# A change to a kernel

A Trainium2 kernel in raw Bass. Each change is traced through the code before it is run; then its result is given, and at the end why.

## The inputs

From the reference program:

~~~python
D_MODEL = 1024
BATCH = 1
SEQ = 128
DEPTH = 2
DEC_BATCH = 1
DEC_SEQ = 256
PAST_LEN = 128
GRID_W = 64
N_MIXERS = 2
N_MLSTM_LAYERS = (DEPTH + 1) // 2
N_ATTN_LAYERS = DEPTH // 2
EPS = 1e-6
M_HEADS = 4
M_DQK = D_MODEL // (2 * M_HEADS)
M_DV = D_MODEL // M_HEADS
M_CHUNK = 128
M_CONV_W = 3
M_QK_DIM = 2 * M_HEADS * M_DQK
M_V_DIM = M_HEADS * M_DV
M_IN_DIM = M_QK_DIM + M_V_DIM + M_V_DIM + 4 * M_HEADS
M_F_BIAS_LO = 3.0
M_F_BIAS_HI = 6.0
A_HEADS = 16
A_KV_HEADS = 4
A_HEAD_DIM = D_MODEL // A_HEADS
A_ROPE_AXIS = A_HEAD_DIM // 2
ROPE_THETA = 10000.0
Q_BLOCK = 128
A_QKV_DIM = (A_HEADS + 2 * A_KV_HEADS) * A_HEAD_DIM
P_HEADS = 8
P_NKEYS = 128
P_NEXPERTS = P_NKEYS * P_NKEYS
P_DKEY = 256
P_TOPK = 16
P_TOKEN_BLOCK = 128
kernel_name = 'hybrid_mlstm_gqa_peer_diffusion_step'
~~~

The reference program's inputs, by name, type and shape:

~~~text
x_prompt: float32 [1, 128, 1024]
x_sample: float32 [1, 256, 1024]
state_mlstm_C: float32 [1, 1, 2, 4, 128, 256]
state_mlstm_n: float32 [1, 1, 2, 4, 128]
state_mlstm_m: float32 [1, 1, 2, 4]
cache_attn_k: float32 [1, 1, 4, 128, 64]
cache_attn_v: float32 [1, 1, 4, 128, 64]
c: float32 [1, 1024]
c_ctx: float32 [1024]
ada_w: float32 [2, 1024, 6144]
ada_b: float32 [2, 6144]
norm_g: float32 [2, 2, 1024]
final_g: float32 [1024]
mlstm_w_in: float32 [1, 1024, 3088]
mlstm_conv_w: float32 [1, 3, 1024]
mlstm_conv_b: float32 [1, 1024]
mlstm_gate_b: float32 [1, 16]
mlstm_head_g: float32 [1, 1024]
mlstm_w_out: float32 [1, 1024, 1024]
attn_w_qkv: float32 [1, 1024, 1536]
attn_q_g: float32 [1, 64]
attn_k_g: float32 [1, 64]
attn_w_out: float32 [1, 1024, 1024]
peer_w_q: float32 [2, 1024, 2048]
peer_subkeys: float32 [2, 8, 2, 128, 128]
peer_u: float32 [2, 16384, 1024]
peer_v: float32 [2, 16384, 1024]
~~~

## The kernel

This version passes the check below. Parts that the changes do not touch are left out, as marked.

~~~python
import concourse.bass as bass
from concourse import mybir
from contextlib import ExitStack
import numpy as np
F32 = mybir.dt.float32
U32 = mybir.dt.uint32
ALU = mybir.AluOpType
ACT = mybir.ActivationFunctionType
AX = mybir.AxisListType
P = 128
D = 1024
KC = D // P
EPS = 1e-6
DEPTH = 2
MH, DQK, DV = 4, 128, 256
KSCALE = DQK ** -0.5
AH, AKV, HD = 16, 4, 64
ASCALE = HD ** -0.5
QKV = (AH + 2 * AKV) * HD
PH, NKEYS, TOPK = 8, 128, 16
NSETS = 2 * PH
EXPERTS = NKEYS * NKEYS
SLOTS = PH * TOPK
GS = 2
GROUPS = SLOTS // GS
QUARTERS = 4
QH = PH // QUARTERS
RING = 6
WC = 256
WRING = 3
BANKS = 6
NEG = -1.0e30
SIDE_PLACES = [(0, 1, 3, 4, 5), (1, 3, 5), (1, 3, 5), (0, 1, 3, 4, 5), (1, 3, 5), (1, 3, 5)]
BLOCKS = {"P": [0], "S": [1, 2]}
COND = [0, 1, 1]
SMALL, _at = {}, 0
for _name, _n in [("ident", P), ("ones", P), ("tri", 2 * P), ("mask", 2 * P), ("iota", TOPK), ("pick", 2),
                  ("cos", 2 * 32), ("sin", 2 * 32), ("cond", 2 * KC), ("ada_b", DEPTH * 48),
                  ("norm_g", DEPTH * 2 * KC), ("final_g", KC), ("head_g", KC), ("conv_w", 3 * KC),
                  ("conv_b", KC), ("gate_b", 16), ("q_g", HD), ("k_g", HD), ("m0", 8), ("w_gate", KC * 16)]:
    SMALL[_name] = (_at, _n)
    _at += _n
NSMALL = _at
def plan():
    def norm(l, w, g):
        for b in BLOCKS[g]:
            yield ("NORM", l, w, b)
            yield ("NT", l, w, b)
    def mlstm(g):
# ... lines 50 to 67 left out
    def attention(g):
        nb = len(BLOCKS[g])
        yield from norm(1, 0, g)
        yield from (("AQKV", g, h) for h in range(3))
        if g == "S":
            yield ("AC", g)
        yield from (("AN", g, b) for b in range(nb))
        yield from (("AT", g, b) for b in range(nb))
        yield from (("AS", g, b, kv) for b in range(nb) for kv in range(AKV))
        yield ("T2", 1, g)
        yield from (("OUT", 1, g, h) for h in range(2))
    def choice(l, g, b, quarters, queries):
        for q in quarters:
            if queries:
                yield ("PQ", l, g, q)
            yield from ((k, l, g, b, q) for k in ("PS", "PT", "PC", "PG"))
    def cost(s):
        both = "S" in s
        return {"MLQK": 13, "MLV": 13, "MLO": 13, "OUT": 13, "PQ": 13, "AQKV": 13, "AS": 11, "MOD": 10}.get(s[0], 0) / (2 - both) \
            or {"MLA": 8, "MLG": 8, "MLN": 10, "PS": 4, "PC": 5, "PG": 7, "PT": 5, "AN": 15, "CONV": 6, "NT": 4}.get(s[0], 6)
# ... lines 88 to 103 left out
    def between(steps, extra):
        for s in steps:
            if s in extra:
                yield extra[s]
            yield s
# ... lines 109 to 131 left out
PLAN = list(plan())
FIRST_SCORES = ("PS", 0, "P", 0, 0)
# ... lines 134 to 186 left out
MOD_ROWS, MOD_COLUMNS = (0, 1, 3, 5), (2, 4, 6, 7)
def weight_tiles(s, A):
    k = s[0]
    def cols(w, first, n, per):
        return [(w[first + j], per * (j + 1) - 1) for j in range(n)]
    if k == "MOD":
# ... lines 193 to 209 left out
def weight_loads(A):
    loads, turns, free_at, tiles = [], {}, {}, 0
    last_early = PLAN.index(("PS", 0, "P", 0, QUARTERS - 1))
    for i, s in enumerate(PLAN):
        for src, last in weight_tiles(s, A):
            n = len(loads)
            place = n % (WRING + RING * GS) if i <= last_early else n % WRING
            turns[place] = turns.get(place, 0) + 1
            loads.append((src, place, turns[place], free_at.get(place, 0)))
            free_at[place] = tiles + last + 1
        tiles += len(psum_tiles(s))
    return loads, free_at
ACT_ENDS = ("INIT", "CONV")
IDLE = {"P": ("INIT", "NORM", "CONV", "MLN", "PT", "PC", "PG", "AN", "FIN", "YOUT"), "A": ("PT", "PC", "OUT", "FIN"),
        "D": ("INIT", "MLQK", "PQ", "AQKV", "T2", "AC", "GATE", "FG")}
def dve_ends(s):
    return s[0] in ("MLV", "MLG", "MLB", "MLN", "MLO", "OUT", "PT", "PC", "PG", "AN", "FIN", "YOUT", "NORM") \
        or (s[0] == "MOD" and s[2] in (1, 4))
def needed(i, who):
    s = PLAN[i]
    def after(*kinds):
        return max(j for j in range(i) if PLAN[j][0] in kinds) + 1
# ... lines 232 to 246 left out
def has_side(order, ring):
    return ring in SIDE_PLACES[order]
def side_sums(n):
    return sum(has_side(g // GROUPS, g % RING) for g in range(n))
def trunk(nc, A, O):
    ctx = ExitStack()
    with ctx:
        def sb(name, shape, dt=F32):
            return ctx.enter_context(nc.sbuf_tensor(name, shape, dt))
        def sem(name):
            return ctx.enter_context(nc.semaphore(name))
# ... lines 258 to 262 left out
        small = sb("small", [P, NSMALL])
        diag = sb("diag", [P, RING * GS, P])
        eidx = sb("eidx", [P, 3, SLOTS], U32)
        gate = sb("gate", [P, 3, SLOTS])
        act_in = sb("act_in", [P, RING, GS])
        act_out = sb("act_out", [P, RING, GS])
        wv = sb("wv", [P, RING, GS])
        cs = sb("cs", [P, KC, 32])
        side = sb("side", [P, D])
        modT = sb("modT", [P, DEPTH, 48, 2])
        gain = sb("gain", [P, DEPTH, 2, KC, 2])
        mod_rows = sb("mod_rows", [P, 2, WC])
        st = sb("st", [P, 256])
        ARENA = 8220
        arena = sb("arena", [P, ARENA])
        def cst(name):
            a, n = SMALL[name]
            return small[:, a:a + n]
        ident, ones = cst("ident"), cst("ones")
        tri = cst("tri").rearrange("p (d n) -> p d n", d=2)
        mask = cst("mask").rearrange("p (d n) -> p d n", d=2)
        norm_g = cst("norm_g").rearrange("p (l w k) -> p l w k", l=DEPTH, w=2)
        ada_b = cst("ada_b").rearrange("p (l n) -> p l n", l=DEPTH)
        conv_w = cst("conv_w").rearrange("p (f j) -> p f j", j=3)
        w_gate = cst("w_gate").rearrange("p (k n) -> p k n", k=KC)
        def area(at, *shape):
            n = 1
            for v in shape:
                n *= v
            assert at + n <= ARENA, (at, shape)
            a = arena[:, at:at + n]
            if len(shape) == 2:
                a = a.rearrange("p (a b) -> p a b", b=shape[1])
            if len(shape) == 3:
                a = a.rearrange("p (a b c) -> p a b c", b=shape[1], c=shape[2])
            return a, at + n
        xn, at = area(0, D)
        raw, _ = area(at, KC, 2 * P + 2)
        hm, _ = area(at, 2, D)
        at += KC * (2 * P + 2)
        cv, at = area(at, KC, 2 * P)
        va, at = area(at, 2, MH, DV + 1)
        Cst, at = area(at, MH, DV + 1)
        W = xn[:, 0:512].rearrange("p (h n) -> p h n", n=P)
        WT = xn[:, 512:1024].rearrange("p (h n) -> p h n", n=P)
# ... lines 308 to 311 left out
        def normed(s):
            return xb[:, 1, :] if s[1:3] == (0, 0) and s[3] > 0 else xn
        qkv, at = area(D, 2, QKV)
        qTa, at = area(at, AH // 2, 2 * P)
        kTa, at = area(at, AKV, 3 * P)
        kdup, at = area(at, AKV, 2, HD)
# ... lines 318 to 321 left out
        qTp, at = area(D, NSETS, 2 * P)
        sc, at = area(at, NSETS, NKEYS)
        cand, at = area(at, PH // 2, TOPK * TOPK)
        top1 = Nflat[:, 0:256].rearrange("p (s k) -> p s k", k=TOPK)
        i1f = Nflat[:, 256:512].rearrange("p (s k) -> p s k", k=TOPK)
        topc = Nflat[:, 512:640].rearrange("p (s k) -> p s k", k=TOPK)
        pij = Nflat[:, 640:896].rearrange("p (a s) -> p a s", a=2)
        i1u = xn[:, 0:256].bitcast(U32).rearrange("p (s k) -> p s k", k=TOPK)
        posu = xn[:, 256:384].bitcast(U32).rearrange("p (s k) -> p s k", k=TOPK)
        piju = xn[:, 384:640].bitcast(U32).rearrange("p (a s) -> p a s", a=2)
        e12 = xn[:, 640:896].rearrange("p (a s) -> p a s", a=2)
        def cols(a, n):
            return st[:, a:a + n]
        ssq, ms, sd, rstd = (cols(i * 20, 20) for i in range(4))
        ig = cols(80, 16).rearrange("p (b d h) -> p b d h", b=2, d=2)
        nlf = cols(96, 16).rearrange("p (b d h) -> p b d h", b=2, d=2)
        bt = cols(112, 32).rearrange("p (b n) -> p b n", b=2)
        rcol = cols(144, 16).rearrange("p (b d h) -> p b d h", b=2, d=2)
        mst = cols(160, 8).rearrange("p (d h) -> p d h", d=2)
        rall, rmx, nMp = cols(168, 4), cols(172, 4), cols(176, 4)
        t12, ae = cols(180, 8), cols(188, 8)
        dww, dw = cols(196, 8), cols(204, 8)
        den, rden = cols(212, 4), cols(216, 4)
        mpp = cols(220, 4)
        smx, nsmx, rsum, rrs = cols(224, 4), cols(228, 4), cols(232, 4), cols(236, 4)
        gsum, grec = cols(240, 8), cols(248, 8)
        gtmp = xn[:, 0:128].rearrange("p (a n) -> p a n", a=4)
        gates_all = gtmp[:, 0].rearrange("p (b n) -> p b n", b=2)
        acc = ctx.enter_context(nc.psum_tensor("acc", [P, D], F32))
        banks = [ctx.enter_context(nc.psum_tensor(f"bank{i}", [P, 512], F32)) for i in range(BANKS)]
        inputs_in = sem("inputs_in")
        w_in = [sem(f"weights_in{i}") for i in range(WRING + RING * GS)]
        loads, last_use = weight_loads(A)
        rows_in = [sem(f"rows_in{i}") for i in range(RING * GS)]
        tile_full = sem("tile_full")
        act_freed, dve_freed = sem("act_emptied_tile"), sem("dve_emptied_tile")
        freed = {"A": act_freed, "D": dve_freed}
        act_step, dve_step = sem("act_step"), sem("dve_step")
        act_chain, dve_chain = sem("act_chain"), sem("dve_chain")
# ... lines 361 to 366 left out
        tops, top_exp, experts_chosen = sem("tops"), sem("top_exp"), sem("experts_chosen")
# ... lines 368 to 382 left out
            def begin(i):
                place["first"] = before[i][0]
                s = PLAN[i]
                if s[0] in (*IDLE[who], "GROUPS") or (s[0] == "PS" and who == "A" and s[4]):
                    return 0, 0, 0, 0, 0
                counts = before[needed(i, who)]
                return (0, counts[1], 0, 0, 0) if s[0] == "PS" and who == "P" else counts
            def tile(j):
                return banks[(place["first"] + j) % BANKS]
            def full(j):
                return place["first"] + j + 1
            def by(j):
                return freed[owner[place["first"] + j][0]]
            def emptied(j):
                return owner[place["first"] + j][1]
            def next_of(sem, k=1):
                key = id(sem)
                seen[key] = seen.get(key, 0) + k
                return seen[key]
            def one():
                place["chain"] += 1
                return 1
            def noted():
                return place["chain"]
            return begin, tile, full, by, emptied, next_of, one, noted
        def weight_place(i):
            return wt[:, i, :] if i < WRING else rows[:, i - WRING, :]
        def tok(b):
            return slice(b * P, (b + 1) * P)
        GORDER = [(0, 0), (0, 1), (0, 2), (1, 0), (1, 1), (1, 2)]
# ... lines 413 to 416 left out
            def straight(g0, g1):
                for g in range(g0, g1):
                    n = base + g
                    body(order, n, g * GS, n % RING, n // RING, g)
# ... lines 421 to 436 left out
        def _(sp):
            sp.dma_start(small[:], A["small"]).then_inc(inputs_in, 16)
            sp.dma_start(x[:, 0, :], A["x_prompt"][0]).then_inc(inputs_in, 16)
            sp.dma_start(x[:, 1:3, :], A["x_sample"][0].rearrange("(b p) n -> p b n", p=P)).then_inc(inputs_in, 16)
            for src, place, turn, free in loads:
                if free:
                    sp.wait_ge(tile_full, free)
                sp.dma_start(weight_place(place)[:, 0:src.shape[1]], src).then_inc(w_in[place], 16)
        @block.gpsimd
        def _(pool):
            for n, (l, b) in enumerate(GORDER):
                for g in range(n * GROUPS, (n + 1) * GROUPS):
                    if g % (GROUPS // QUARTERS) == 0:
                        pool.wait_ge(experts_chosen, g // (GROUPS // QUARTERS) + 1)
                    if g >= RING:
                        pool.wait_ge(summed, g - RING + 1)
# ... lines 453 to 465 left out
            begin, tile, full, by, emptied, next_of, one, noted = places("P")
            used = [0]
            def open_tile(j):
                if full(j) > BANKS:
                    pe.wait_ge(by(j - BANKS), emptied(j - BANKS))
                return tile(j)
            def mm(out, lhsT, rhs, start, stop):
                return nc.tensor.matmul(out, lhsT, rhs, start=start, stop=stop)
            def weights():
                _, place, turn, _ = loads[used[0]]
                used[0] += 1
                pe.wait_ge(w_in[place], 16 * turn)
                return weight_place(place).rearrange("p (k n) -> p k n", k=KC)
            def product(out, lhs, rhs):
                for k in range(KC):
                    last = mm(out, lhs(k), rhs(k), k == 0, k == KC - 1)
                return last
            def transposes(out, ins):
                for i, a in enumerate(ins):
                    last = nc.tensor.transpose(out[:, i * P:(i + 1) * P], a, ident)
                return last
            def by_token(n_tiles, blocks):
                for j in range(n_tiles):
                    w = weights()
                    for b in range(blocks):
                        t = open_tile(j * blocks + b)
                        product(t[:, 0:WC], lambda k: hT[:, k, tok(b)], lambda k: w[:, k, :]).then_inc(tile_full, 1)
            def by_feature(n_tokens):
                for j in range(2):
                    w = weights()
                    for i in range(2):
                        t = open_tile(2 * j + i)
                        product(t[:, 0:n_tokens], lambda k: w[:, k, i * P:(i + 1) * P],
                                lambda k: hT[:, k, 0:n_tokens]).then_inc(tile_full, 1)
            def on_all_partitions(j, column):
                for i in range(2):
                    t = open_tile(j + i)
                    for k in range(4):
                        last = mm(t[:, k * P:(k + 1) * P], column(4 * i + k).to_broadcast([P, P]), ident, True, True)
                    last.then_inc(tile_full, 1)
            def add_up(order, n, ring, first):
                pe.wait_ge(diags, n + 1)
                for j in range(GS - has_side(order, ring)):
                    r = ring * GS + j
                    for h in range(2):
                        last = nc.tensor.matmul(acc[:, h * 512:(h + 1) * 512], diag[:, r, :],
                                                rows[:, r, D + h * 512:D + (h + 1) * 512],
                                                start=first and j == 0, stop=True, skip_group_check=True)
                last.then_inc(summed, 1)
            def group(order, n, slot, ring, turn, g):
                if g == 2 and n >= GROUPS:
                    pe.wait_ge(sum_read, n // GROUPS)
                if g is None or g >= 2:
                    add_up(order, n - 2, (ring - 2) % RING, g == 2)
            def last_groups(order, n):
                add_up(order, n - 2, (n - 2) % RING, False)
                add_up(order, n - 1, (n - 1) % RING, False)
# ... lines 523 to 648 left out
                    def values(i):
                        pe.wait_ge(by(4 + i), emptied(4 + i))
                        for c in range(nk):
                            v = vc[:, kv, :] if nk == 3 and c == 0 else \
                                qkv[:, c - (nk == 3), (AH + AKV + kv) * HD:(AH + AKV + kv + 1) * HD]
                            last = mm(out[:, i * HD:(i + 1) * HD], pTa[i % 2][:, c * P:(c + 1) * P], v,
                                      c == 0, c == nk - 1)
                        return last
# ... lines 657 to 670 left out
        def _(act):
            begin, tile, full, by, emptied, next_of, one, noted = places("A")
            sent = {"stored": 0, "state_out": 0}
            def f(out, in_, func, **kw):
                return nc.scalar.activation(out, in_, func, **kw)
            def copy_tile(j, out, n=512, view=None):
                act.wait_ge(tile_full, full(j))
                t = tile(j)[:, 0:n]
                f(out, view(t) if view else t, ACT.Copy).then_inc(act_freed, 1)
            def rsqrt_parts(src, out=xn):
                f(out, src, ACT.Square, accum_out=ssq[:, 0:1]).then_inc(squares, 1)
                act.wait_ge(mean_sq, next_of(mean_sq))
                f(sd[:, 0:1], ms[:, 0:1], ACT.Sqrt).then_inc(root, 1)
            def diagonals(order, n, ring):
                act.wait_ge(weighted, n + 1)
                for j in range(GS - has_side(order, ring)):
                    last = f(diag[:, ring * GS + j, :], ident, ACT.Copy, scale=wv[:, ring, j:j + 1])
                last.then_inc(diags, 1)
            def group(order, n, slot, ring, turn, g):
                act.wait_ge(dots, n + 1)
                f(act_out[:, ring, :], act_in[:, ring, :], ACT.Gelu).then_inc(gelus, 1)
                if g != 0:
                    diagonals(order, n - 1, (ring - 1) % RING)
            def last_groups(order, n):
                diagonals(order, n - 1, (n - 1) % RING)
            def store(out, in_):
                act.dma_start(out, in_).then_inc(stored, 16)
                sent["stored"] += 1
            act.wait_ge(inputs_in, 48)
            for n_entry in in_order("A"):
# ... lines 701 to 757 left out
                elif k == "MLG":
                    n = 8 * len(BLOCKS[s[1]])
                    act.wait_ge(abs_gate, next_of(abs_gate))
                    f(gtmp[:, 2, 0:n], gtmp[:, 1, 0:n], ACT.Exp, scale=-1.0).then_inc(act_chain, one())
                    act.wait_ge(act_chain, noted())
                    f(gtmp[:, 3, 0:n], gtmp[:, 2, 0:n], ACT.Ln, bias=1.0).then_inc(soft_gate, 1)
                elif k == "MLA":
                    _, g, d, b = s
# ... lines 766 to 770 left out
                    act.wait_ge(maxima, next_of(maxima))
                    f(ae, t12, ACT.Exp).then_inc(act_chain, one())
                    for h in range(MH):
                        last = f(W[:, h, :], W[:, h, :], ACT.Exp, bias=nMp[:, h:h + 1])
# ... lines 775 to 783 left out
                elif k == "MLC":
                    _, g, d, b = s
                    act.wait_ge(carry_in, next_of(carry_in))
                    f(dw, dww, ACT.Exp).then_inc(carry_exp, 1)
                    if g == "P":
                        act.wait_ge(by(MH), emptied(MH))
# ... lines 790 to 819 left out
                elif k == "PQ":
                    _, l, g, q = s
                    n = P * len(BLOCKS[g])
                    for i in range(4):
                        copy_tile(i, qTp[:, 4 * q + i, 0:n], n)
                elif k == "PS":
                    _, l, g, b, part = s
                    for i in range(2 * (part == 0)):
                        copy_tile(1 + i, xb[:, GORDER.index((l, BLOCKS[g][b])) % 2, i * 512:(i + 1) * 512])
                elif k == "PG":
                    tc = topc[:, s[4] * QH:(s[4] + 1) * QH, :]
                    act.wait_ge(tops, next_of(tops))
                    f(tc, tc, ACT.Exp).then_inc(top_exp, 1)
                elif k == "AQKV":
                    _, g, third = s
                    nb = len(BLOCKS[g])
                    for j in range(2):
                        for b in range(nb):
                            c = (2 * third + j) * WC
                            copy_tile(j * nb + b, qkv[:, b, c:c + WC], WC)
                elif k == "AN":
                    _, g, b = s
                    act.wait_ge(mean_sq, next_of(mean_sq))
                    f(sd[:], ms[:], ACT.Sqrt).then_inc(root, 1)
                    if g == "P":
# ... lines 845 to 858 left out
                    copy_tile(2, kTa[:, :, tok(b + (g == "S"))], 512, lambda t: t.rearrange("p (v n) -> p v n", n=P))
                elif k == "AS":
                    _, g, b, kv = s
                    n = P if g == "P" else 3 * P
                    for i in range(4):
# ... lines 864 to 866 left out
                        f(prA[i][:, 0:n], t[:, 0:n], ACT.Exp, bias=nsmx[:, i:i + 1], scale=ASCALE,
                                   accum_out=rsum[:, i:i + 1]).then_inc(act_freed, 1)
                elif k == "GATE":
                    for i in range(2):
# ... lines 871 to 882 left out
        def _(dve):
            begin, tile, full, by, emptied, next_of, one, noted = places("D")
            V = nc.vector
            def bc(ap, n):
                return ap.unsqueeze(len(ap.shape)).to_broadcast([*ap.shape, n])
            def rsqrt(n, width):
                V.tensor_scalar(ms[:, 0:n], ssq[:, 0:n], 1.0 / width, EPS, ALU.mult, ALU.add).then_inc(mean_sq, 1)
                dve.wait_ge(root, next_of(root))
                V.reciprocal(rstd[:, 0:n], sd[:, 0:n]).then_inc(dve_chain, one())
                dve.wait_ge(dve_chain, noted())
            def top16(vals, idx, srcs):
                sets = range(len(srcs))
                for e in sets:
                    V.max(vals[:, e, 0:8], srcs[e]).then_inc(dve_chain, one())
                dve.wait_ge(dve_chain, noted())
                for e in sets:
                    V.max_index(idx[:, e, 0:8], vals[:, e, 0:8], srcs[e]).then_inc(dve_chain, one())
                dve.wait_ge(dve_chain, noted())
                for e in sets:
                    V.match_replace(srcs[e], vals[:, e, 0:8], srcs[e], NEG).then_inc(dve_chain, one())
                dve.wait_ge(dve_chain, noted())
                for e in sets:
                    V.max(vals[:, e, 8:16], srcs[e]).then_inc(dve_chain, one())
                dve.wait_ge(dve_chain, noted())
                for e in sets:
                    last = V.max_index(idx[:, e, 8:16], vals[:, e, 8:16], srcs[e])
                    if e < len(srcs) - 1:
                        last.then_inc(dve_chain, one())
                last.then_inc(dve_step, 1)
            def weigh(b, n, slot, ring):
                dve.wait_ge(gelus, n + 1)
                g = gate[:, b, slot:slot + GS] if isinstance(slot, int) else gate[:, b, bass.ds(slot, GS)]
                V.tensor_tensor(wv[:, ring, :], act_out[:, ring, :], g, ALU.mult).then_inc(weighted, 1)
            def add_up(n, ring):
                dve.wait_ge(weighted, n + 1)
                V.scalar_tensor_tensor(side[:], rows[:, ring * GS + GS - 1, D:2 * D], wv[:, ring, GS - 1:GS], side[:],
                                       ALU.mult, ALU.add).then_inc(side_summed, 1)
            def group(b, place):
                def body(order, n, slot, ring, turn, g):
# ... lines 922 to 936 left out
            def last_groups(b):
                def body(order, n):
                    weigh(b, n - 1, SLOTS - GS, (n - 1) % RING)
                    if has_side(order, (n - 1) % RING):
                        add_up(n - 1, (n - 1) % RING)
                return body
            V.memset(cs[:], 0.0).then_inc(zeroed, 1)
            dve.wait_ge(inputs_in, 48)
            for n_entry in in_order("D"):
# ... lines 946 to 1068 left out
                elif k == "MLB":
                    _, g, d, b = s
                    for h in range(MH):
# ... lines 1072 to 1077 left out
                        else:
# ... lines 1079 to 1081 left out
                            dve.wait_ge(by(h), emptied(h))
                    V.tensor_scalar(den, Nn[:, :, DV], -1.0, None, ALU.mult).then_inc(dve_chain, one())
                    dve.wait_ge(dve_chain, noted())
                    V.tensor_tensor(den, den, Nn[:, :, DV], ALU.max).then_inc(dve_chain, one())
                    dve.wait_ge(dve_chain, noted())
                    V.tensor_tensor(den, den, ae[:, 4:8], ALU.max).then_inc(dve_chain, one())
                    dve.wait_ge(dve_chain, noted())
                    V.reciprocal(rden, den).then_inc(dve_chain, one())
                    dve.wait_ge(dve_chain, noted())
                    out = hm[:, b, :].rearrange("p (h v) -> p h v", v=DV)
                    if d == 0:
                        V.tensor_tensor(out, Nn[:, :, 0:DV], bc(rden, DV), ALU.mult).then_inc(dve_step, 1)
                    else:
                        V.tensor_tensor(Nn[:, :, 0:DV], Nn[:, :, 0:DV], bc(rden, DV), ALU.mult).then_inc(dve_chain, one())
                        dve.wait_ge(dve_chain, noted())
                        V.tensor_tensor(out, out, Nn[:, :, 0:DV], ALU.add).then_inc(dve_step, 1)
                elif k == "MLC":
                    _, g, d, b = s
                    V.tensor_tensor(mpp, mst[:, d, :], rall, ALU.max).then_inc(dve_chain, one())
                    dve.wait_ge(dve_chain, noted())
                    V.tensor_tensor(dww[:, 0:4], mst[:, d, :], mpp, ALU.subtract).then_inc(dve_chain, one())
                    dve.wait_ge(dve_chain, noted())
                    V.tensor_tensor(dww[:, 4:8], rcol[:, b, d, :], mpp, ALU.subtract).then_inc(carry_in, 1)
                    V.tensor_tensor(mst[:, d, :], mpp, bt[:, b, 8 + 4 * d:12 + 4 * d], ALU.subtract).then_inc(dve_chain, one())
                    dve.wait_ge(dve_chain, noted())
                    dve.wait_ge(carry_exp, next_of(carry_exp))
                    V.tensor_scalar(dw[:, 4:8], dw[:, 4:8], KSCALE, None, ALU.mult).then_inc(dve_chain, one())
                    dve.wait_ge(dve_chain, noted())
                    dve.wait_ge(tile_full, full(0))
                    t = tile(0)
                    V.tensor_tensor(W, t[:].rearrange("p (h n) -> p h n", n=P), bc(dw[:, 4:8], P), ALU.mult).then_inc(dve_freed, 1)
                    if g == "P" and d == 1:
                        dve.wait_ge(state_out, 48)
# ... lines 1115 to 1123 left out
                elif k == "MLN":
                    if s[1] == "P":
                        dve.wait_ge(state_out, 96)
                    for b in range(len(BLOCKS[s[1]])):
                        h4 = hm[:, b, :].rearrange("p (h v) -> p h v", v=DV)
                        V.tensor_tensor(Nn[:, :, 0:DV], h4, h4, ALU.mult).then_inc(dve_chain, one())
                        dve.wait_ge(dve_chain, noted())
                        V.tensor_reduce(ssq[:, 0:MH], Nn[:, :, 0:DV], AX.X, ALU.add).then_inc(dve_chain, one())
                        dve.wait_ge(dve_chain, noted())
                        rsqrt(MH, DV)
# ... lines 1134 to 1167 left out
                elif k == "PS":
                    n = slice(2 * QH * s[4], 2 * QH * (s[4] + 1))
                    dve.wait_ge(tile_full, full(0))
                    V.tensor_copy(sc[:, n, :], tile(0)[:].rearrange("p (e n) -> p e n", n=NKEYS)).then_inc(dve_freed, 1)
                elif k == "PT":
                    q = s[4]
                    n = slice(2 * QH * q, 2 * QH * (q + 1))
                    top16(top1[:, n, :], i1u[:, n, :], [sc[:, e, :] for e in range(n.start, n.stop)])
                elif k == "PC":
                    q = s[4]
                    n = slice(QH * q, QH * (q + 1))
                    t2 = top1.rearrange("p (h a) k -> p h a k", a=2)[:, n]
                    c4 = cand[:, 0:QH, :].rearrange("p h (i j) -> p h i j", j=TOPK)
                    V.tensor_tensor(c4, bc(t2[:, :, 0, :], TOPK),
                                           t2[:, :, 1, :].unsqueeze(2).to_broadcast([P, QH, TOPK, TOPK]), ALU.add).then_inc(dve_chain, one())
                    dve.wait_ge(dve_chain, noted())
                    top16(topc[:, n, :], posu[:, n, :], [cand[:, h, :] for h in range(QH)])
                elif k == "PG":
                    _, l, g, b, part = s
                    blk = BLOCKS[g][b]
                    nh = QH
                    heads = slice(part * nh, (part + 1) * nh)
                    n = slice(part * nh * TOPK, (part + 1) * nh * TOPK)
                    tc = topc[:, heads, :]
                    V.tensor_copy(gsum[:, 0:nh], tc[:, :, 0]).then_inc(dve_chain, one())
                    dve.wait_ge(dve_chain, noted())
                    V.tensor_tensor(tc, tc, bc(gsum[:, 0:nh], TOPK), ALU.subtract).then_inc(tops, 1)
                    pos = posu.rearrange("p h k -> p (h k)")[:, n]
                    V.tensor_scalar(piju[:, 0, n], pos, 4, None, ALU.logical_shift_right).then_inc(dve_chain, one())
                    V.tensor_scalar(piju[:, 1, n], pos, 15, None, ALU.bitwise_and).then_inc(dve_chain, one())
                    keys = i1f[:, 2 * part * nh:2 * (part + 1) * nh, :]
                    V.tensor_copy(keys, i1u[:, 2 * part * nh:2 * (part + 1) * nh, :]).then_inc(dve_chain, one())
                    dve.wait_ge(dve_chain, noted())
                    V.tensor_copy(pij[:, :, n], piju[:, :, n]).then_inc(dve_chain, one())
                    dve.wait_ge(dve_chain, noted())
                    place_of = [cand[:, 0:nh, :].rearrange("p a b -> p (a b)"), sc[:, 2 * part * nh:2 * (part + 1) * nh, :].rearrange("p a b -> p (a b)")]
                    keys = keys.rearrange("p (h a) k -> p h a k", a=2)
                    slots = nh * TOPK
                    for a in range(2):
                        V.tensor_tensor(place_of[a].rearrange("p (s e) -> p s e", e=TOPK), bc(pij[:, a, n], TOPK),
                                             cst("iota").unsqueeze(1).to_broadcast([P, slots, TOPK]), ALU.is_equal).then_inc(dve_chain, one())
                    dve.wait_ge(dve_chain, noted())
                    for a in range(2):
                        hot4 = place_of[a].rearrange("p (h s e) -> p h s e", h=nh, e=TOPK)
                        V.tensor_tensor(hot4, hot4, keys[:, :, a, :].unsqueeze(2).to_broadcast([P, nh, TOPK, TOPK]), ALU.mult).then_inc(dve_chain, one())
                    dve.wait_ge(dve_chain, noted())
                    for a in range(2):
                        V.tensor_reduce(e12[:, a, n], place_of[a].rearrange("p (s e) -> p s e", e=TOPK), AX.X, ALU.add).then_inc(dve_chain, one())
                    dve.wait_ge(dve_chain, noted())
                    V.scalar_tensor_tensor(e12[:, 0, n], e12[:, 0, n], float(NKEYS), e12[:, 1, n], ALU.mult, ALU.add).then_inc(dve_chain, one())
                    dve.wait_ge(dve_chain, noted())
                    V.tensor_scalar(eidx[:, blk, n], e12[:, 0, n], float(l * EXPERTS), None, ALU.add).then_inc(experts_chosen, 1)
                    dve.wait_ge(top_exp, next_of(top_exp))
                    V.tensor_reduce(gsum[:, 0:nh], tc, AX.X, ALU.add).then_inc(dve_chain, one())
                    dve.wait_ge(dve_chain, noted())
                    V.reciprocal(grec[:, 0:nh], gsum[:, 0:nh]).then_inc(dve_chain, one())
                    dve.wait_ge(dve_chain, noted())
                    V.tensor_tensor(gate[:, blk, n].rearrange("p (h k) -> p h k", k=TOPK), tc, bc(grec[:, 0:nh], TOPK), ALU.mult)\
                        .then_inc(dve_step, 1)
                elif k == "AN":
                    _, g, b = s
                    heads = AH + AKV
                    w = qkv[:, b, 0:heads * HD]
                    w3 = w.rearrange("p (h n) -> p h n", n=HD)
                    V.tensor_tensor(sq20, w, w, ALU.mult).then_inc(dve_chain, one())
                    dve.wait_ge(dve_chain, noted())
                    V.tensor_reduce(ssq, sq20.rearrange("p (h n) -> p h n", n=HD), AX.X, ALU.add).then_inc(dve_chain, one())
                    dve.wait_ge(dve_chain, noted())
                    rsqrt(heads, HD)
                    V.tensor_tensor(w3, w3, bc(rstd, HD), ALU.mult).then_inc(dve_chain, one())
                    dve.wait_ge(dve_chain, noted())
                    V.tensor_tensor(w3[:, 0:AH], w3[:, 0:AH], cst("q_g").unsqueeze(1).to_broadcast([P, AH, HD]), ALU.mult).then_inc(dve_chain, one())
                    dve.wait_ge(dve_chain, noted())
                    last = V.tensor_tensor(w3[:, AH:], w3[:, AH:], cst("k_g").unsqueeze(1).to_broadcast([P, AKV, HD]), ALU.mult)
# ... lines 1242 to 1245 left out
                    else:
# ... lines 1247 to 1250 left out
                        for a in range(2):
# ... lines 1252 to 1256 left out
                            V.tensor_tensor(t1, x1, ss, ALU.mult).then_inc(dve_chain, one())
                            V.tensor_tensor(t2, x2, ss, ALU.mult).then_inc(dve_chain, one())
                            dve.wait_ge(dve_chain, noted())
                            V.tensor_tensor(x1, x1, cc, ALU.mult).then_inc(dve_chain, one())
                            V.tensor_tensor(x2, x2, cc, ALU.mult).then_inc(dve_chain, one())
                            dve.wait_ge(dve_chain, noted())
                            V.tensor_tensor(x1, x1, t2, ALU.subtract).then_inc(dve_chain, one())
                            last = V.tensor_tensor(x2, x2, t1, ALU.add)
                            if a == 0:
# ... lines 1266 to 1268 left out
                elif k == "AT":
                    _, g, b = s
                    keys = qkv[:, b, AH * HD:(AH + AKV) * HD].rearrange("p (v n) -> p v n", n=HD)
                    V.tensor_copy(kdup[:, :, 0, :], keys).then_inc(dve_chain, one())
                    dve.wait_ge(dve_chain, noted())
                    V.tensor_copy(kdup[:, :, 1, :], keys).then_inc(key_pairs, 1)
                elif k == "AS":
                    _, g, b, kv = s
                    n = P if g == "P" else 3 * P
                    for i in range(4):
                        dve.wait_ge(tile_full, full(i))
                        t = tile(i)
                        V.tensor_reduce(smx[:, i:i + 1], t[:, 0:n], AX.X, ALU.max).then_inc(dve_chain, one())
                        dve.wait_ge(dve_chain, noted())
                        V.tensor_scalar(nsmx[:, i:i + 1], smx[:, i:i + 1], -ASCALE, None, ALU.mult).then_inc(row_max, 1)
                    for i in range(4):
                        dve.wait_ge(tile_full, full(4 + i))
                        t = tile(4 + i)
                        V.tensor_copy(pTa[i % 2][:, 0:n], t[:, 0:n]).then_inc(dve_freed, 1)
                    V.reciprocal(rrs, rsum).then_inc(dve_chain, one())
                    dve.wait_ge(dve_chain, noted())
                    dve.wait_ge(tile_full, full(8))
                    t = tile(8)
                    o = qkv[:, b, kv * 4 * HD:(kv * 4 + 4) * HD].rearrange("p (h n) -> p h n", n=HD)
                    V.tensor_tensor(o, t[:, 0:4 * HD].rearrange("p (h n) -> p h n", n=HD), bc(rrs, HD), ALU.mult).then_inc(dve_freed, 1)
                elif k == "FIN":
                    _, l, b = s
                    dve.wait_ge(summed, (GORDER.index((l, b)) + 1) * GROUPS)
                    dve.wait_ge(side_summed, side_sums((GORDER.index((l, b)) + 1) * GROUPS))
                    V.tensor_tensor(xn, acc[:], side[:], ALU.add).then_inc(sum_read, 1)
                    dve.wait_ge(sum_read, next_of(sum_read))
                    V.tensor_tensor(xn, xn, gbc, ALU.mult).then_inc(dve_chain, one())
                    dve.wait_ge(dve_chain, noted())
                    V.tensor_tensor(x[:, b, :], x[:, b, :], xn, ALU.add).then_inc(dve_step, 1)
                elif k == "YOUT":
                    b = s[1]
# ... lines 1305 to 1309 left out
_OUTS = [("y_prompt", (1, 128, 1024)), ("y_sample", (1, 256, 1024)), ("new_C", (1, 1, 2, 4, 128, 256)),
         ("new_n", (1, 1, 2, 4, 128)), ("new_m", (1, 1, 2, 4)), ("new_k", (1, 1, 4, 128, 64)), ("new_v", (1, 1, 4, 128, 64))]
def small_inputs(v):
    f = np.float32
    s = np.arange(P)
    def by_feature(a):
        return np.ascontiguousarray(a).reshape(-1, P).T
    def everywhere(a):
        return np.broadcast_to(np.ascontiguousarray(a).reshape(1, -1), (P, a.size))
    half = HD // 4
    inv = 10000.0 ** (-np.arange(half, dtype=f) / half)
    t = np.arange(2 * P)
    ang = np.concatenate([(t // 64).astype(f)[:, None] * inv, (t % 64).astype(f)[:, None] * inv], -1).astype(f)
    rope = lambda a: a.astype(f).reshape(2, P, 32).transpose(1, 0, 2).reshape(P, 64)
    upto, since = s[:, None] <= s[None, :], s[:, None] >= s[None, :]
    parts = {
        "ident": np.eye(P, dtype=f), "ones": np.ones((P, P), f),
        "tri": np.concatenate([upto, since], 1).astype(f),
        "mask": np.where(np.concatenate([since, upto], 1), 0.0, NEG).astype(f),
        "pick": (s[:, None] % 32 == np.arange(2)).astype(f), "iota": everywhere(np.arange(TOPK, dtype=f)), "cos": rope(np.cos(ang)), "sin": rope(np.sin(ang)),
        "cond": np.stack([v["c_ctx"].reshape(P, KC), v["c"].reshape(P, KC)], -1).reshape(P, 2 * KC),
        "ada_b": by_feature(v["ada_b"]), "norm_g": by_feature(v["norm_g"]), "final_g": by_feature(v["final_g"]),
        "head_g": by_feature(v["mlstm_head_g"]),
        "conv_w": v["mlstm_conv_w"][0].reshape(3, KC, P).transpose(2, 1, 0).reshape(P, 3 * KC),
        "conv_b": by_feature(v["mlstm_conv_b"]), "gate_b": everywhere(v["mlstm_gate_b"]),
        "q_g": everywhere(v["attn_q_g"]), "k_g": everywhere(v["attn_k_g"]), "m0": everywhere(v["state_mlstm_m"]),
        "w_gate": v["mlstm_w_in"][0, :, 3072:].reshape(KC, P, 16).transpose(1, 0, 2).reshape(P, KC * 16),
    }
    return np.ascontiguousarray(np.concatenate([parts[n] for n in SMALL], 1))
def tiles_of(w):
    layers, _, n = w.shape
    w = w.reshape(layers, KC, P, n // WC, WC).transpose(0, 3, 2, 1, 4)
    return np.ascontiguousarray(w).reshape(layers * (n // WC), P, KC * WC)
def kernel(**inputs):
# ... lines 1344 to 1353 left out
    keys = v["peer_subkeys"].reshape(DEPTH, QUARTERS, 2 * QH * NKEYS, P)
# ... lines 1355 to 1357 left out
    A = {n: nc.dram_tensor(f"in_{n}", a.shape, mybir.dt.from_np(a.dtype), kind="ExternalInput").ap() for n, a in arrays.items()}
    O = {n: nc.dram_tensor(f"out_{n}", shape, F32, kind="ExternalOutput").ap() for n, shape in _OUTS}
# ... lines 1360 to 1363 left out
~~~

## The check

Each version is built for the chip and then run in the instruction-level simulator with its race detector on. The run must end, and the outputs must be finite and agree with the reference within bounds. A version can fail by a data race, a semaphore race, a deadlock, NaN or inf, wrong values, a read of memory that it has not written, or a refusal by the build. The simulator fills memory that was never written with NaN and refuses most reads of bytes that still belong to an earlier tile.

## Change 1, to the kernel above

~~~diff
--- before.py
+++ after.py
@@ -30,11 +30,16 @@
 WRING = 3
 BANKS = 6
 NEG = -1.0e30
+PAIRS = [(0, 1, 16), (1, 3, 8), (4, 4, 3), (8, 8, 1)]
+assert all(j < w for i0, n, w in PAIRS for i in range(i0, i0 + n) for j in range(TOPK) if (i + 1) * (j + 1) <= TOPK)
+NPAIRS = sum(n * w for _, n, w in PAIRS)
+PAIR_STARTS = np.cumsum([0] + [w for _, n, w in PAIRS for _ in range(n)])[:TOPK]
+PACK = 64
 SIDE_PLACES = [(0, 1, 3, 4, 5), (1, 3, 5), (1, 3, 5), (0, 1, 3, 4, 5), (1, 3, 5), (1, 3, 5)]
 BLOCKS = {"P": [0], "S": [1, 2]}
 COND = [0, 1, 1]
 SMALL, _at = {}, 0
-for _name, _n in [("ident", P), ("ones", P), ("tri", 2 * P), ("mask", 2 * P), ("iota", TOPK), ("pick", 2),
+for _name, _n in [("ident", P), ("ones", P), ("tri", 2 * P), ("mask", 2 * P), ("iota", TOPK), ("starts", TOPK), ("strides", TOPK), ("pick", 2),
                   ("cos", 2 * 32), ("sin", 2 * 32), ("cond", 2 * KC), ("ada_b", DEPTH * 48),
                   ("norm_g", DEPTH * 2 * KC), ("final_g", KC), ("head_g", KC), ("conv_w", 3 * KC),
                   ("conv_b", KC), ("gate_b", 16), ("q_g", HD), ("k_g", HD), ("m0", 8), ("w_gate", KC * 16)]:
@@ -272,7 +277,7 @@
         modT = sb("modT", [P, DEPTH, 48, 2])
         gain = sb("gain", [P, DEPTH, 2, KC, 2])
         mod_rows = sb("mod_rows", [P, 2, WC])
-        st = sb("st", [P, 256])
+        st = sb("st", [P, 240])
         ARENA = 8220
         arena = sb("arena", [P, ARENA])
         def cst(name):
@@ -344,7 +349,7 @@
         den, rden = cols(212, 4), cols(216, 4)
         mpp = cols(220, 4)
         smx, nsmx, rsum, rrs = cols(224, 4), cols(228, 4), cols(232, 4), cols(236, 4)
-        gsum, grec = cols(240, 8), cols(248, 8)
+        gsum, grec = cols(224, 2 * QH), cols(224 + 2 * QH, QH)
         gtmp = xn[:, 0:128].rearrange("p (a n) -> p a n", a=4)
         gates_all = gtmp[:, 0].rearrange("p (b n) -> p b n", b=2)
         acc = ctx.enter_context(nc.psum_tensor("acc", [P, D], F32))
@@ -829,7 +834,9 @@
                 elif k == "PG":
                     tc = topc[:, s[4] * QH:(s[4] + 1) * QH, :]
                     act.wait_ge(tops, next_of(tops))
-                    f(tc, tc, ACT.Exp).then_inc(top_exp, 1)
+                    for h in range(QH):
+                        last = f(tc[:, h, :], tc[:, h, :], ACT.Exp, bias=gsum[:, h:h + 1], accum_out=gsum[:, QH + h:QH + h + 1])
+                    last.then_inc(top_exp, 1)
                 elif k == "AQKV":
                     _, g, third = s
                     nb = len(BLOCKS[g])
@@ -1177,11 +1184,14 @@
                     q = s[4]
                     n = slice(QH * q, QH * (q + 1))
                     t2 = top1.rearrange("p (h a) k -> p h a k", a=2)[:, n]
-                    c4 = cand[:, 0:QH, :].rearrange("p h (i j) -> p h i j", j=TOPK)
-                    V.tensor_tensor(c4, bc(t2[:, :, 0, :], TOPK),
-                                           t2[:, :, 1, :].unsqueeze(2).to_broadcast([P, QH, TOPK, TOPK]), ALU.add).then_inc(dve_chain, one())
-                    dve.wait_ge(dve_chain, noted())
-                    top16(topc[:, n, :], posu[:, n, :], [cand[:, h, :] for h in range(QH)])
+                    at = 0
+                    for i0, m, w in PAIRS:
+                        c4 = cand[:, 0:QH, at:at + m * w].rearrange("p h (i j) -> p h i j", j=w)
+                        V.tensor_tensor(c4, bc(t2[:, :, 0, i0:i0 + m], w),
+                                        t2[:, :, 1, 0:w].unsqueeze(2).to_broadcast([P, QH, m, w]), ALU.add).then_inc(dve_chain, one())
+                        at += m * w
+                    dve.wait_ge(dve_chain, noted())
+                    top16(topc[:, n, :], posu[:, n, :], [cand[:, h, 0:NPAIRS] for h in range(QH)])
                 elif k == "PG":
                     _, l, g, b, part = s
                     blk = BLOCKS[g][b]
@@ -1189,38 +1199,47 @@
                     heads = slice(part * nh, (part + 1) * nh)
                     n = slice(part * nh * TOPK, (part + 1) * nh * TOPK)
                     tc = topc[:, heads, :]
-                    V.tensor_copy(gsum[:, 0:nh], tc[:, :, 0]).then_inc(dve_chain, one())
-                    dve.wait_ge(dve_chain, noted())
-                    V.tensor_tensor(tc, tc, bc(gsum[:, 0:nh], TOPK), ALU.subtract).then_inc(tops, 1)
+                    V.tensor_scalar(gsum[:, 0:nh], tc[:, :, 0], -1.0, None, ALU.mult).then_inc(tops, 1)
                     pos = posu.rearrange("p h k -> p (h k)")[:, n]
-                    V.tensor_scalar(piju[:, 0, n], pos, 4, None, ALU.logical_shift_right).then_inc(dve_chain, one())
-                    V.tensor_scalar(piju[:, 1, n], pos, 15, None, ALU.bitwise_and).then_inc(dve_chain, one())
+                    V.tensor_copy(pij[:, 0, n], pos).then_inc(dve_chain, one())
                     keys = i1f[:, 2 * part * nh:2 * (part + 1) * nh, :]
                     V.tensor_copy(keys, i1u[:, 2 * part * nh:2 * (part + 1) * nh, :]).then_inc(dve_chain, one())
                     dve.wait_ge(dve_chain, noted())
-                    V.tensor_copy(pij[:, :, n], piju[:, :, n]).then_inc(dve_chain, one())
-                    dve.wait_ge(dve_chain, noted())
-                    place_of = [cand[:, 0:nh, :].rearrange("p a b -> p (a b)"), sc[:, 2 * part * nh:2 * (part + 1) * nh, :].rearrange("p a b -> p (a b)")]
                     keys = keys.rearrange("p (h a) k -> p h a k", a=2)
                     slots = nh * TOPK
-                    for a in range(2):
-                        V.tensor_tensor(place_of[a].rearrange("p (s e) -> p s e", e=TOPK), bc(pij[:, a, n], TOPK),
-                                             cst("iota").unsqueeze(1).to_broadcast([P, slots, TOPK]), ALU.is_equal).then_inc(dve_chain, one())
-                    dve.wait_ge(dve_chain, noted())
-                    for a in range(2):
-                        hot4 = place_of[a].rearrange("p (h s e) -> p h s e", h=nh, e=TOPK)
-                        V.tensor_tensor(hot4, hot4, keys[:, :, a, :].unsqueeze(2).to_broadcast([P, nh, TOPK, TOPK]), ALU.mult).then_inc(dve_chain, one())
-                    dve.wait_ge(dve_chain, noted())
-                    for a in range(2):
-                        V.tensor_reduce(e12[:, a, n], place_of[a].rearrange("p (s e) -> p s e", e=TOPK), AX.X, ALU.add).then_inc(dve_chain, one())
-                    dve.wait_ge(dve_chain, noted())
-                    V.scalar_tensor_tensor(e12[:, 0, n], e12[:, 0, n], float(NKEYS), e12[:, 1, n], ALU.mult, ALU.add).then_inc(dve_chain, one())
-                    dve.wait_ge(dve_chain, noted())
-                    V.tensor_scalar(eidx[:, blk, n], e12[:, 0, n], float(l * EXPERTS), None, ALU.add).then_inc(experts_chosen, 1)
+                    packed = top1[:, 2 * part * nh:(2 * part + 1) * nh, :]
+                    V.scalar_tensor_tensor(packed, keys[:, :, 0, :], float(NKEYS * PACK),
+                                           cst("strides").unsqueeze(1).to_broadcast([P, nh, TOPK]), ALU.mult, ALU.add).then_inc(dve_chain, one())
+                    place_of = [cand[:, 0:nh, :].rearrange("p a b -> p (a b)"), sc[:, 2 * part * nh:2 * (part + 1) * nh, :].rearrange("p a b -> p (a b)")]
+                    V.tensor_tensor(place_of[0].rearrange("p (s e) -> p s e", e=TOPK), bc(pij[:, 0, n], TOPK),
+                                    cst("starts").unsqueeze(1).to_broadcast([P, slots, TOPK]), ALU.is_ge).then_inc(dve_chain, one())
+                    dve.wait_ge(dve_chain, noted())
+                    V.scalar_tensor_tensor(packed[:, :, 1:], keys[:, :, 0, 0:TOPK - 1], float(-NKEYS * PACK), packed[:, :, 1:],
+                                           ALU.mult, ALU.add).then_inc(dve_chain, one())
+                    dve.wait_ge(dve_chain, noted())
+                    hot = [place_of[a].rearrange("p (h s e) -> p h s e", h=nh, e=TOPK) for a in range(2)]
+                    V.tensor_tensor(hot[0], hot[0], packed.unsqueeze(2).to_broadcast([P, nh, TOPK, TOPK]), ALU.mult).then_inc(dve_chain, one())
+                    dve.wait_ge(dve_chain, noted())
+                    V.tensor_reduce(e12[:, 0, n], place_of[0].rearrange("p (s e) -> p s e", e=TOPK), AX.X, ALU.add).then_inc(dve_chain, one())
+                    dve.wait_ge(dve_chain, noted())
+                    V.tensor_copy(piju[:, 0, n], e12[:, 0, n]).then_inc(dve_chain, one())
+                    dve.wait_ge(dve_chain, noted())
+                    V.tensor_scalar(piju[:, 1, n], piju[:, 0, n], PACK - 1, None, ALU.bitwise_and).then_inc(dve_chain, one())
+                    dve.wait_ge(dve_chain, noted())
+                    V.tensor_tensor(pij[:, 1, n], pos, piju[:, 1, n], ALU.subtract).then_inc(dve_chain, one())
+                    dve.wait_ge(dve_chain, noted())
+                    V.tensor_tensor(place_of[1].rearrange("p (s e) -> p s e", e=TOPK), bc(pij[:, 1, n], TOPK),
+                                    cst("iota").unsqueeze(1).to_broadcast([P, slots, TOPK]), ALU.is_equal).then_inc(dve_chain, one())
+                    V.scalar_tensor_tensor(e12[:, 0, n], e12[:, 0, n], float(l * EXPERTS * PACK), piju[:, 1, n],
+                                           ALU.add, ALU.subtract).then_inc(dve_chain, one())
+                    dve.wait_ge(dve_chain, noted())
+                    V.tensor_tensor(hot[1], hot[1], keys[:, :, 1, :].unsqueeze(2).to_broadcast([P, nh, TOPK, TOPK]), ALU.mult).then_inc(dve_chain, one())
+                    dve.wait_ge(dve_chain, noted())
+                    V.tensor_reduce(e12[:, 1, n], place_of[1].rearrange("p (s e) -> p s e", e=TOPK), AX.X, ALU.add).then_inc(dve_chain, one())
+                    dve.wait_ge(dve_chain, noted())
+                    V.scalar_tensor_tensor(eidx[:, blk, n], e12[:, 0, n], 1.0 / PACK, e12[:, 1, n], ALU.mult, ALU.add).then_inc(experts_chosen, 1)
                     dve.wait_ge(top_exp, next_of(top_exp))
-                    V.tensor_reduce(gsum[:, 0:nh], tc, AX.X, ALU.add).then_inc(dve_chain, one())
-                    dve.wait_ge(dve_chain, noted())
-                    V.reciprocal(grec[:, 0:nh], gsum[:, 0:nh]).then_inc(dve_chain, one())
+                    V.reciprocal(grec[:, 0:nh], gsum[:, nh:2 * nh]).then_inc(dve_chain, one())
                     dve.wait_ge(dve_chain, noted())
                     V.tensor_tensor(gate[:, blk, n].rearrange("p (h k) -> p h k", k=TOPK), tc, bc(grec[:, 0:nh], TOPK), ALU.mult)\
                         .then_inc(dve_step, 1)
@@ -1326,7 +1345,9 @@
         "ident": np.eye(P, dtype=f), "ones": np.ones((P, P), f),
         "tri": np.concatenate([upto, since], 1).astype(f),
         "mask": np.where(np.concatenate([since, upto], 1), 0.0, NEG).astype(f),
-        "pick": (s[:, None] % 32 == np.arange(2)).astype(f), "iota": everywhere(np.arange(TOPK, dtype=f)), "cos": rope(np.cos(ang)), "sin": rope(np.sin(ang)),
+        "pick": (s[:, None] % 32 == np.arange(2)).astype(f), "iota": everywhere(np.arange(TOPK, dtype=f)),
+        "starts": everywhere(PAIR_STARTS.astype(f)), "strides": everywhere(np.diff(PAIR_STARTS, prepend=0).astype(f)),
+        "cos": rope(np.cos(ang)), "sin": rope(np.sin(ang)),
         "cond": np.stack([v["c_ctx"].reshape(P, KC), v["c"].reshape(P, KC)], -1).reshape(P, 2 * KC),
         "ada_b": by_feature(v["ada_b"]), "norm_g": by_feature(v["norm_g"]), "final_g": by_feature(v["final_g"]),
         "head_g": by_feature(v["mlstm_head_g"]),
~~~

### Trace

1. The hunks, in order.
   - Constants: `PAIRS`, `NPAIRS`, `PAIR_STARTS` and `PACK = 64` are added. `small` gains `starts` and `strides`, 16 columns each.
   - `st` shrinks from 256 to 240 columns.
   - `gsum` moves to columns 224..227 and `grec` to 228..229, over `smx` and `nsmx`.
   - ACT `PG`: two Exps with `bias=gsum[:, h:h + 1]` and `accum_out`. Only the second increments `top_exp`.
   - DVE `PC`: four adds fill `cand[:, 0:2, 0:60]`, and `top16` runs over 60 candidates.
   - DVE `PG`: the max is negated into `gsum` (increment `tops`). The index decode uses `pij`, `piju`, `packed` (in `top1`), `cand`, `sc` and `e12`. The sum over `tc` goes.
   - `small_inputs`: the two new constants.

2. Constants. Widths are 16; 8,8,8; 3,3,3,3; eight times 1. `NPAIRS` = 16+24+12+8 = 60. `PAIR_STARTS` = 0,16,24,32,40,43,46,49,52,53,...,59, which is 16 values. The assert needs j < w wherever (i+1)(j+1) <= 16: i=1 gives j<=7 (w 8), i=4 gives j<=2 (w 3), i=8 gives j=0 (w 1). It holds. A dropped pair has at least 16 pairs no smaller than itself, since both lists descend, so the top 16 values survive.

3. `strides` = `np.diff(PAIR_STARTS, prepend=0)` = 0,16,8,8,8,3,3,3,3,1,1,1,1,1,1,1. The running sum through i is start i, up to 59, below `PACK`. Both parts have 16 columns, which matches `SMALL`. The concatenation goes by `SMALL` order, so the dict order is harmless. They arrive in the `small` DMA, behind `dve.wait_ge(inputs_in, 48)`.

4. Space. `small` grows by 128 bytes per partition and `st` drops by 64: net +64 bytes. The declarations of `x`, `xb`, `hT`, `wt` and `rows` are left out, so the total cannot be formed. Every visible `cols` ends by 240: `rrs` is `cols(236, 4)` and `grec` ends at 230.

5. `PC` shapes. For (4,4,3), `at` = 40, and `cand[:, 0:2, 40:52]` becomes [P,2,4,3]. The first operand is `t2[:, :, 0, 4:8]` broadcast over 3; the second is `t2[:, :, 1, 0:3]` broadcast over 4. The last trip is 52:60 with w=1. Each has three free dims, as the Trainium skill's three 3-D patterns for tensor_tensor allow ("DVE: scalar operands, raw-bit mode, write accounting and state across instructions"). The writes are disjoint, and one wait on the last of four `one()` counts covers them. `top16` reads 0:60 only, so old columns 60..255 never enter.

6. Decode. `packed` = `top1[:, 4q:4q+2, :]`, two rows, first key*8192 + stride. After the wait, columns 1.. get -8192*key[i-1]. `is_ge` against `starts` is 1 for every e <= i. The sum telescopes to key[i]*8192 + start[i]. Check pos=44: starts 0,16,24,32,40,43 are met, so i=5, start 43, j=1. In the pair layout, position 44 is row 5, column 1. It matches.

7. Exactness. The maximum is 127*8192+59, near 1.04 million; layer 1 adds 16384*64 = 1048576. All stay below 2^24, where the fp32 ALU is exact. The copy to `piju` (U32) is of whole numbers. `bitwise_and` with 63 has U32 input and output, the same form as the removed `15` mask. `pos - piju` gives j. (e12 + l*2^20) - start, times 1/64, is 128*key + 16384*l, an integer; adding the second key gives the old index. Mixed fp32 and U32 streams are converted on load.

8. Does `packed` destroy something still read? `top1` for this quarter is read by `PC` and by `PT`'s `top16`; `PG` follows both in `choice`. The first write to it comes after a chain wait on later DVE work. The next `PT` rewrites its rows before reading them. This closes.

9. Chain inside `PG`. `pij[:, 0, n]` and `keys` are written, then waited. `packed` and `place_of[0]` are written, then waited. The in-place update of `packed[:, :, 1:]` reads and writes the same elements and is waited. Multiply, reduce, copy, mask and subtract each have a wait behind them. `is_equal` into `sc` and the in-place `e12[:, 0, n]` touch different bytes, and one wait follows. The `eidx` write follows the wait on `e12[:, 1, n]`. `place_of[0]` is 512 columns and `slots`*16 = 512, so `is_ge` writes all of it before the multiply.

10. The removed wait. Before, the `gsum` copy and its `dve_chain` wait stood ahead of the first read of `pos`. Now `V.tensor_copy(pij[:, 0, n], pos)` follows a `tensor_scalar` with no wait. The last `max_index` of `PC` writes `posu` and increments `dve_step` only. Is the read ordered? The skill's page on VectorE perf modes warns that the DRAIN does not make a same-engine read-after-write safe. The order must then come from the step-level waits. `PG` is not in `IDLE["D"]`, so `begin` returns `before[needed(i, who)]`; `needed` and the waits on those counts are partly left out.

11. Printed evidence on that. `PT` reads `sc` at once, though `PS` wrote it with only `dve_freed`. `AT` reads `qkv` at once after `AN`'s final unwaited `last`. The passing code has no wait inside those steps ahead of these reads, so the step entry must carry the DVE's own counts for them. `dve_ends` lists `PC`, whose last `max_index` increments `dve_step`. This suggests that entry to `PG` covers `posu`, but the printed lines do not prove the entry index for `PG`. It remains the main risk.

12. ACT side. `tops` is raised by the `tensor_scalar` that wrote `gsum[:, 0:2]`. `topc` 8:16 was waited for before `PC`'s last `max_index` pass. That `max_index` still reads `topc`, which ACT then overwrites; it precedes the `tops` increment on VectorE's strict FIFO queue. exp(tc - max) equals the old value, and `accum_out` lands in `gsum[:, 2]` and `[:, 3]`, the sums. `top_exp` sits on the later Exp, and ScalarE is strict FIFO too. Reciprocal reads `gsum[:, 2:4]` after `top_exp`. Bias and accumulator are [P,1] fp32 in SBUF, the form `AS` uses.

13. Aliasing with `AS`. Could ACT still read `nsmx` while DVE writes `gsum` or `grec`? In `AS`, DVE waits for tiles 4..7, the transposes of the Exp outputs, so the four Exps have ended. `gsum` itself covers only `smx`, which DVE alone reads. In the other direction, DVE leaves `PG` only after `top_exp`, so ACT has finished with `gsum` before `smx` is rewritten. The `grec` reader is the gate multiply; `AS` writes `nsmx` only after a chain wait behind its own reduce. No value crosses a step. This closes.

14. Weighing. The arithmetic, bounds, operand forms and cross-engine order close on printed lines. The riskiest new access is the unwaited read of `pos` (step 10). It rests on the step-entry wait implied by `begin` and by `dve_ends` naming `PC`. If that wait were absent for `PG`, a data race would come first. The forecast is a pass, with that race as the alternative.

Verdict before the run: it passes the check (chance of passing: 75 in 100).

### Result

The version failed with a data race.

~~~text
RaceCondition: Single-core race (core 0)
READ(arena) without proper synchronization with prior op WRITE(arena) which is DVE instruction #198, but this READ is only synchronized with DVE instructions through #197.
Prior Instruction I-12403 : DVE MaxIndex out=[dt.uint32@arena_set+280:[[8220, 128], [1, 8]]] in=[dt.float32@Nn_set+536:[[1028, 128], [1, 8]], dt.float32@arena_set+7424:[[8220, 128], [1, 60]]]  update:S[dve_step]++1
Current Instruction I-12411 : DVE TensorCopy out=[dt.float32@Nn_set+640:[[1028, 128], [1, 32]]] in=[dt.uint32@arena_set+256:[[8220, 128], [1, 32]]]  update:S[dve_chain]++1
~~~

## Trying a fix

Step 10. MaxIndex #198 writes arena columns 280..287 (`posu`, quarter 0, second head) and increments `dve_step`; the copy into `pij[:, 0, n]` reads 256..287, ordered only through #197. A chain wait behind a DVE instruction later than #198 must precede that copy; the `keys` copy can carry it.

~~~diff
--- before.py
+++ after.py
@@ -1202,7 +1202,8 @@
                     V.tensor_scalar(gsum[:, 0:nh], tc[:, :, 0], -1.0, None, ALU.mult).then_inc(tops, 1)
                     pos = posu.rearrange("p h k -> p (h k)")[:, n]
-                    V.tensor_copy(pij[:, 0, n], pos).then_inc(dve_chain, one())
                     keys = i1f[:, 2 * part * nh:2 * (part + 1) * nh, :]
                     V.tensor_copy(keys, i1u[:, 2 * part * nh:2 * (part + 1) * nh, :]).then_inc(dve_chain, one())
+                    dve.wait_ge(dve_chain, noted())
+                    V.tensor_copy(pij[:, 0, n], pos).then_inc(dve_chain, one())
                     dve.wait_ge(dve_chain, noted())
                     keys = keys.rearrange("p (h a) k -> p h a k", a=2)
~~~

The `keys` copy reads `i1u`, which `PC`'s chain waits already cover, and its own completion follows #198 on the in-order DVE. The added wait then orders the read of `pos`. The number of `one()` calls is unchanged, so no count shifts, and no space is added. The remaining risk is a fault in the new decode or in the `gsum` overlay that this early race hid; the printed lines show none. Chance of passing: 88 in 100.

The patched version passed the check.

The run confirms that a chain wait behind the `keys` copy orders the read of `pos`, and that no other fault shows in the check; the patched version was not run on a chip. The patch cures the fault. It keeps every part of the change and gives up only that the `pij` and `keys` copies were issued with no wait between them.

## Why change 1 failed

The deciding rule behind the message: on VectorE, a same-engine read needs a wait or an explicit drain covering the write. Before the change, the `gsum` copy's `dve_chain` increment and the wait on it stood ahead of the first read of `pos`. That wait on a later DVE instruction also covered the MaxIndex. The change turned the increment into `tops`, for ACT, and dropped the wait.

The Trainium skill's page on VectorE perf modes agrees that program order is not enough, but measured that one intervening DVE op removes stale reads. In the failing version the negating `tensor_scalar` intervenes, so a chip would likely read the right values; the checker objects because no wait covers the write. MaxIndex was not among the measured cases, and the failing version was not run on a chip.

The trace in hindsight. Step 10 found the right pair and asked the right question. Step 11 leaned the wrong way, though it said that the printed lines do not prove the order and kept it as the main risk. It argued from `PT` and `AT`, which have no wait at their start, that "the step entry must carry the DVE's own counts", and took `dve_ends` naming `PC` as support. That list says which steps end with an increment, not that the DVE waits for its own. Step 14 then rested the pass on that inference.

The removed pair, `V.tensor_copy(gsum[:, 0:nh], tc[:, :, 0]).then_inc(dve_chain, one())` and its wait, was printed. So was the fact that the last `max_index` increments only `dve_step`. Together they showed an order that the change took away and nothing printed put back.

Step 12 leans on strict FIFO for completion of the two Exps and of the MaxIndex that reads `topc`. FIFO is stated for the queues. The patched version keeps both patterns, and passed in the simulator.

To carry over. When an edit to a VectorE sequence removes a chain wait along with the instruction that it served, list every earlier same-engine write that the wait also covered, above all one whose only increment goes to a semaphore meant for other engines, and find a printed wait before the first read of each.
